# A change to a kernel

A Trainium2 kernel in Tile. Each change is traced through the code before it is run; then its result is given, and at the end why.

## The inputs

From the reference program:

~~~python
D_MODEL = 2048
BATCH = 1
SEQ = 256
DEPTH = 1
HEAD_DIM = 128
N_ATTN_HEADS = 8
ATTN_WIDTH = N_ATTN_HEADS * HEAD_DIM
MOBA_BLOCK = 256
MOBA_TOPK = 3
Q_CHUNK = 32
ROPE_THETA = 10000.0
SSM_WIDTH = D_MODEL // 2
SSM_GROUP = 16
SSM_GROUPS = SSM_WIDTH // SSM_GROUP
SSM_STATE = 64
FFN_HIDDEN = 5632
CONV_WIDTH = 3
N_BRANCHES = 2
N_MOD = 6
IN_WIDTH = 3 * ATTN_WIDTH + SSM_WIDTH + N_BRANCHES * D_MODEL
EPS = 1e-6
NEG_INF = -1e30
kernel_name = 'moba_s5_gated_hybrid_block'
~~~

The reference program's inputs, by name, type and shape:

~~~text
x: float32 [1, 256, 2048]
c: float32 [1, 2048]
positions: int32 [1, 256]
w_mod: float32 [1, 2048, 12288]
b_mod: float32 [1, 12288]
norm1_g: float32 [1, 2048]
w_in: float32 [1, 2048, 8192]
q_norm_g: float32 [1, 128]
k_norm_g: float32 [1, 128]
ssm_lambda_re: float32 [1, 64, 64]
ssm_lambda_im: float32 [1, 64, 64]
ssm_log_dt: float32 [1, 64]
ssm_b_re: float32 [1, 64, 64, 16]
ssm_b_im: float32 [1, 64, 64, 16]
ssm_c_re: float32 [1, 64, 16, 64]
ssm_c_im: float32 [1, 64, 16, 64]
ssm_d: float32 [1, 1024]
w_glu: float32 [1, 1024, 1024]
b_glu: float32 [1, 1024]
w_attn_br: float32 [1, 1024, 2048]
w_ssm_br: float32 [1, 1024, 2048]
w_out: float32 [1, 2048, 2048]
norm2_g: float32 [1, 2048]
w_up: float32 [1, 2048, 11264]
conv_w: float32 [1, 3, 11264]
conv_b: float32 [1, 11264]
w_down: float32 [1, 5632, 2048]
~~~

## The kernel

This version passes the check below.

~~~python
import math
from contextlib import ExitStack
import numpy as np
import concourse.bass as bass
import concourse.tile as tile
from concourse import mybir
from concourse._compat import with_exitstack
F32 = mybir.dt.float32
F32R = mybir.dt.float32r
BF16 = mybir.dt.bfloat16
I32 = mybir.dt.int32
AF = mybir.ActivationFunctionType
ALU = mybir.AluOpType
AX = mybir.AxisListType
PSUM = bass.MemoryType.PSUM
D = 2048
S = 256
H = 8
DH = 128
HID = 5632
EPS = 1e-6
NEG = -2.0 ** 100
RND = 12582912.0
def _parts(value, bits, n):
    out = []
    for i in range(n - 1):
        e = math.floor(math.log2(abs(value))) + 1
        q = 2.0 ** (e - bits)
        p = math.floor(value / q) * q
        out.append(p)
        value -= p
    out.append(float(np.float32(value)))
    return out
@with_exitstack
def block_kernel(ctx: ExitStack, tc: tile.TileContext, I, out):
    nc = tc.nc
    V, A, PE, DMA = nc.vector, nc.scalar, nc.tensor, nc.sync
    const = ctx.enter_context(tc.tile_pool(name="const", bufs=1))
    wp = ctx.enter_context(tc.tile_pool(name="wp", bufs=1))
    act = ctx.enter_context(tc.tile_pool(name="act", bufs=1))
    sm = ctx.enter_context(tc.tile_pool(name="sm", bufs=2))
    ps = ctx.enter_context(tc.tile_pool(name="ps", bufs=1, space=PSUM))
    def mm_tile(shape, name):
        return ps.tile(shape, F32, name=name, tag="mm", bufs=2)
    def bu_tile(shape, name):
        return ps.tile(shape, F32, name=name, tag="bu", bufs=1)
    def py_tile(shape, name):
        return ps.tile(shape, F32, name=name, tag="py", bufs=1)
    def m1_tile(shape, name):
        return ps.tile(shape, F32, name=name, tag="m1", bufs=1)
    def e8(name, dt=F32, shape=(128, 8, 256)):
        return act.tile(list(shape), dt, name=name, tag="e8", bufs=5)
    def pair(kind, c, name, dt=F32R):
        return act.tile([128, 2, 256], dt, name=name, tag=f"{kind}{c}", bufs=1)
    def pairs(kind, c0, n, name):
        tiles = [pair(kind, c, name) for c in range(c0, c0 + n)]
        return lambda k: tiles[k // 2][:, k % 2]
    def head(name, dt=F32):
        return act.tile([128, 256], dt, name=name, tag="head", bufs=16)
    def w4(name, shape, dt=F32):
        if int(np.prod(shape[1:])) > 512:
            return post.tile(list(shape), dt, name=name, tag="w8", bufs=2)
        return sm.tile(list(shape), dt, name=name, tag="w4", bufs=2)
    def wsrc(w, kb, c0):
        return w[kb, c0 // 512]
    CHUNKS = (2, 2, 4, 4, 4)
    EARLY = (2, 1, 1, 1, 1)
    RAW, MRAW, WB, RB = 5, 4, 3, 2
    FIRST = 2
    LATE = 6
    X_AT = (12, 17, 26, 30)
    R_SET, R_SCAN, R_SCAN2, R_QK, R_ATT = 0.9, 0.95, 1.6, 2.0, 2.2
    R_LAST, R_GAP, R_PAP, R_GLU, R_PPP, R_OUT, R_FFN = 1.0, 1.3, 1.3, 0.6, 0.4, 0.9, 0.34
    plan = []
    loaded = []
    place = {"load": 0}
    ring = {"w": lambda: wp.tile([128, 2, 512], F32, name="raw", tag="raw", bufs=RAW)}
    room = {"w": RAW, "mod": MRAW}
    held = {"w": 0, "mod": 0}
    def ring_of(i):
        return "mod" if plan[i][0] == "m" and "mod" in ring else "w"
    def load_next():
        kind, src, _ = plan[place["load"]]
        r = ring_of(place["load"])
        held[r] += 1
        raw = ring[r]()
        if r == "mod" and "lo" in place:
            V.tensor_copy(raw[:, 0, 0:1], place["lo"][:, 0, 0:1].bitcast(F32))
        flat = raw.rearrange("p a b -> p (a b)")
        DMA.dma_start(flat, src)
        loaded.append((raw, r))
        place["load"] += 1
    behind = {}
    def after(inst, earlier):
        tc.add_manual_dep(inst.ins, earlier.ins.name,
                          mybir.DependencyInfo(mybir.DependencyClass.NoSync, mybir.DependencyReason.DATA),
                          reason="order")
    def follow(inst):
        if "mod" in behind:
            after(inst, behind.pop("mod"))
    def unload(i):
        held[loaded[i][1]] -= 1
        loaded[i] = None
    def load_ahead():
        while place["load"] < len(plan):
            r = ring_of(place["load"])
            if held[r] >= room[r]:
                break
            load_next()
    def load_until(i):
        while place["load"] <= i and place["load"] < len(plan):
            load_next()
    bg = []
    agenda = {}
    clock = {"step": 0}
    def later(n, fn):
        agenda.setdefault(clock["step"] + n, []).append(fn)
    def spread(g, rate, first=False):
        bg.insert(0 if first else len(bg), [g, rate, 0.0])
    def run_bg():
        for entry in list(bg):
            entry[2] += entry[1]
            while entry[2] >= 1.0:
                entry[2] -= 1.0
                if next(entry[0], None) is None:
                    bg.remove(entry)
                    break
    def take_back(g):
        bg[:] = [entry for entry in bg if entry[0] is not g]
    def drain(g):
        for _ in g:
            pass
        take_back(g)
    hi_lo = {}
    def split_hi(i):
        hi = wp.tile([128, 2, 512], F32R, name="whi", tag="whi", bufs=WB)
        A.copy(hi, loaded[i][0])
        hi_lo[i] = [hi, None]
    def split_lo(i):
        lo = wp.tile([128, 2, 512], F32R, name="wlo", tag="wlo", bufs=WB)
        V.tensor_sub(lo, loaded[i][0], hi_lo[i][0].bitcast(F32))
        hi_lo[i][1] = lo
        place["lo"] = lo
        unload(i)
    weights = []
    done = {"plan": 0, "hi": 0}
    def add_weights(src, fn):
        weights.append(len(plan))
        plan.append(("w", src, fn))
    def add_mod(src, fn):
        plan.append(("m", src, fn))
    def split_ahead(n):
        while done["hi"] <= n + WB - 1 and done["hi"] < len(weights):
            load_until(weights[done["hi"]])
            split_hi(weights[done["hi"]])
            split_lo(weights[done["hi"]])
            done["hi"] += 1
    def go(end=None):
        while done["plan"] < (len(plan) if end is None else end):
            i = done["plan"]
            kind, _, fn = plan[i]
            if kind == "m":
                load_until(i)
                load_ahead()
                fn(loaded[i][0])
                unload(i)
                done["plan"] += 1
                continue
            split_ahead(weights.index(i, max(0, done["hi"] - 4)))
            load_ahead()
            fn(*hi_lo.pop(i))
            for f in agenda.pop(clock["step"], []):
                f()
            run_bg()
            clock["step"] += 1
            done["plan"] += 1
    def flush():
        while agenda:
            clock["step"] = min(agenda)
            for f in agenda.pop(clock["step"]):
                f()
    def chan_block(name, w, c0, kbs, act_hi, act_lo, post, k0=0, w0=None, seed=None, groups=None):
        st = {}
        def step(u, hi, lo):
            if u == 0:
                if groups:
                    st["m"] = []
                    for make, ms in zip((mm_tile, bu_tile, py_tile), groups):
                        part = make([128, len(ms), 256], name)
                        st["m"] += [part[:, i] for i in range(len(ms))]
                else:
                    st["p"] = mm_tile([128, 4, 256], name)
                    st["m"] = [st["p"][:, m] for m in range(4)]
                if seed is not None:
                    src = seed()
                    if isinstance(src, list):
                        for m in range(4):
                            A.copy(st["m"][m], src[m])
                    else:
                        A.copy(st["p"].rearrange("p a b -> p (a b)"), src)
            p = st["m"]
            starts = [ms[0] for ms in groups] if groups else (0, 2)
            for m in range(4):
                ms = slice(128 * m, 128 * m + 128)
                for k in range(2):
                    kk = k0 + 2 * u + k
                    first = u == 0 and k == 0 and seed is None
                    follow(PE.matmul(p[m], hi[:, k, ms], act_hi(kk), start=first and m in starts,
                                     stop=False, skip_group_check=True))
                    PE.matmul(p[m], hi[:, k, ms], act_lo(kk), start=False, stop=False,
                              skip_group_check=True)
                    PE.matmul(p[m], lo[:, k, ms], act_hi(kk), start=False,
                              stop=u == kbs - 1 and k == 1, skip_group_check=True)
                for ms in groups if groups and u == kbs - 1 else ():
                    if ms[-1] == m:
                        post(p, ms)
            if u == kbs - 1 and not groups:
                later(1, lambda: post(st["p"]))
        for u in range(kbs):
            add_weights(wsrc(w, (w0 if w0 is not None else k0 // 2) + u, c0),
                        lambda hi, lo, u=u: step(u, hi, lo))
    def tok_block(name, w, c0, kbs, act_hi, act_lo, post, k0=0, seed=None):
        st = {}
        def step(u, hi, lo):
            if u == 0:
                st["p"] = mm_tile([128, 2, 512], name)
                if seed is not None:
                    A.copy(st["p"], seed())
            p = st["p"]
            for k in range(2):
                kk = k0 + 2 * u + k
                for t in range(2):
                    ts = slice(128 * t, 128 * t + 128)
                    follow(PE.matmul(p[:, t], act_hi(kk)[:, ts], hi[:, k],
                                     start=u == 0 and k == 0 and seed is None, stop=False,
                                     skip_group_check=True))
                    PE.matmul(p[:, t], act_hi(kk)[:, ts], lo[:, k], start=False, stop=False,
                              skip_group_check=True)
                    PE.matmul(p[:, t], act_lo(kk)[:, ts], hi[:, k], start=False,
                              stop=(u == kbs - 1 and k == 1), skip_group_check=True)
            if u == kbs - 1:
                later(1, lambda: post(p))
        for u in range(kbs):
            add_weights(wsrc(w, k0 // 2 + u, c0), lambda hi, lo, u=u: step(u, hi, lo))
    G = nc.gpsimd
    p0 = const.tile([128, 272], F32, name="p0")
    p1 = const.tile([128, 496], F32, name="p1")
    HI, LO = [None] * 8, [None] * 8
    h_hi = lambda k: HI[k // 2][:, k % 2]
    h_lo = lambda k: LO[k // 2][:, k % 2]
    scr = e8("scr", shape=(128, 2048))
    used = [0]
    def take(*shape, dt=F32):
        size = int(np.prod(shape))
        a = scr[:, used[0]:used[0] + size]
        used[0] += size
        assert used[0] <= 2048
        a = a if dt == F32 else a.bitcast(dt)
        if len(shape) == 2:
            a = a.rearrange("p (a b) -> p a b", b=shape[1])
        return a
    A.dma_start(p0, I["p0"])
    xT = [pair("lo", c, "xT", F32) for c in range(8)]
    for c in range(8):
        DMA.dma_start(xT[c].rearrange("p a n -> p (a n)"), I["xT"][c])
    cpad = const.tile([128, 16, 32], F32, name="cpad")
    G.memset(cpad, 0.0)
    ones = const.tile([128, 128], F32, name="ones")
    G.memset(ones, 1.0)
    p2 = take(416)
    norm1_g, norm2_g, b_mod, ident = p0[:, 16:32], p0[:, 32:48], p0[:, 48:144], p0[:, 144:272]
    ssm_d, b_glu, conv_b = p1[:, 0:8], p1[:, 8:16], p1[:, 16:104]
    conv_w, mask = p1[:, 104:368].rearrange("p (i n) -> p i n", i=3), p1[:, 368:496]
    ident_b = const.tile([128, 128], BF16, name="ident_b")
    mask_b = const.tile([128, 128], BF16, name="mask_b")
    A.activation(cpad[:, :, 0], p0[:, 0:16], AF.Silu)
    def rsqrt(y, v, t):
        V.tensor_scalar(y.bitcast(I32), v.bitcast(I32), -0.5, 1597463007.0, op0=ALU.mult, op1=ALU.add)
        for _ in range(3):
            V.scalar_tensor_tensor(t, y, -0.5, y, op0=ALU.mult, op1=ALU.mult)
            V.tensor_mul(t, t, v)
            V.scalar_tensor_tensor(y, t, 1.5, y, op0=ALU.add, op1=ALU.mult)
    two_pi = 2.0 * math.pi
    def reduce_2pi(x, k):
        for period, parts in ((two_pi * 8192.0, _parts(two_pi * 8192.0, 8, 6)),
                              (two_pi, _parts(two_pi, 10, 4)),
                              (two_pi, _parts(two_pi, 10, 4))):
            V.tensor_scalar(k, x, 1.0 / period, RND, op0=ALU.mult, op1=ALU.add)
            V.tensor_scalar(k, k, RND, None, op0=ALU.subtract)
            for c in parts:
                V.scalar_tensor_tensor(x, k, -c, x, op0=ALU.mult, op1=ALU.add)
            yield 1
        V.tensor_scalar(x, x, math.pi, -math.pi, op0=ALU.min, op1=ALU.max)
    def sincos(s, c, x, k):
        V.scalar_tensor_tensor(k, x, -1.0, x, op0=ALU.mult, op1=ALU.max)
        V.tensor_scalar(k, k, -1.0, math.pi / 2, op0=ALU.mult, op1=ALU.add)
        A.activation(s, x, AF.Sin)
        A.activation(c, k, AF.Sin)
    def exp_exact(y, x, k, r, ki):
        V.tensor_scalar(x, x, 88.72, -100.0, op0=ALU.min, op1=ALU.max)
        V.tensor_scalar(k, x, 1.0 / math.log(2.0), RND, op0=ALU.mult, op1=ALU.add)
        V.tensor_scalar(k, k, RND, None, op0=ALU.subtract)
        l1, l2 = _parts(math.log(2.0), 16, 2)
        V.scalar_tensor_tensor(r, k, -l1, x, op0=ALU.mult, op1=ALU.add)
        V.scalar_tensor_tensor(r, k, -l2, r, op0=ALU.mult, op1=ALU.add)
        yield 1
        V.tensor_scalar(y, r, 1.0 / 40320.0, None, op0=ALU.mult)
        for i in range(7, 0, -1):
            V.scalar_tensor_tensor(y, y, 1.0 / math.factorial(i), r, op0=ALU.add, op1=ALU.mult)
        yield 1
        V.tensor_scalar(y, y, 1.0, None, op0=ALU.add)
        V.tensor_scalar(k, k, 126.0, 0.0, op0=ALU.add, op1=ALU.max)
        V.tensor_scalar(ki, k, 8388608.0, None, op0=ALU.mult)
        V.tensor_mul(y, y, ki.bitcast(F32))
        V.tensor_scalar(y, y, 2.0, None, op0=ALU.mult)
    def mod_block(part, k0, nk, finish, ps_tile, lag=0):
        st = {}
        n = 128 * nk
        per = 1024 // n
        def step(kb, raw):
            if kb == 0:
                st["p"] = ps_tile([128, n], "modp")
            raw = raw.rearrange("p a b -> p (a b)").rearrange("p (k n) -> p k n", n=n)
            for i in range(per):
                k = per * kb + i
                r0 = 32 * (k % 4)
                mm = PE.matmul(st["p"][r0:r0 + 32], cpad[:, k], raw[:, i], start=k < 4, stop=k >= 12,
                               tile_position=(0, r0))
                if "mod" in behind:
                    after(mm, behind["mod"])
                behind["mod"] = mm
            if kb == 16 // per - 1:
                rows = sm.tile([128, n], F32, name="rows", tag="rows", bufs=RB)
                A.copy(rows, st["p"])
                if lag:
                    later(lag, lambda: finish(rows))
                else:
                    finish(rows)
        at = 32 * (0, 1, 3, 4).index(part) + 8 * (k0 // 4) + 2 * (k0 % 4)
        parts = [(I["w_m"][at + kb], lambda raw, kb=kb: step(kb, raw)) for kb in range(16 // per)]
        size = max(1, 4 // per)
        return [parts[i:i + size] for i in range(0, len(parts), size)]
    def cols_of(rows, part, k0, nk, dst):
        p = m1_tile([128, nk, 128], "modt")
        for m in range(nk):
            PE.transpose(p[:, m], rows[:, 128 * m:128 * m + 128], ident)
        V.tensor_reduce(dst[:, k0:k0 + nk], p[:, :, 0:128:32], axis=AX.X, op=ALU.add)
        V.tensor_add(dst[:, k0:k0 + nk], dst[:, k0:k0 + nk], b_mod[:, 16 * part + k0:16 * part + k0 + nk])
    def gate_block(part, k0, nk, cb, dst):
        st = {}
        base = 16 * (part // 5)
        def step(k, half, raw):
            flat = raw.rearrange("p a b -> p (a b)")
            if k == 0 and half == 0:
                st["s"] = sm.tile([128, nk, 2], F32, name="gsum", tag="gsum")
                V.tensor_copy(st["s"].rearrange("p a b -> p (a b)"), rb[:, 0:2 * nk])
            sums = st["s"]
            V.scalar_tensor_tensor(flat, flat, 1.0, cb[:, 1024 * half:1024 * half + 1024], op0=ALU.mult,
                                   op1=ALU.mult, accum_out=sums[:, k, half:half + 1])
            if k == nk - 1 and half == 1:
                ks = slice(k0, k0 + nk)
                V.tensor_add(dst[:, ks], sums[:, :, 0], sums[:, :, 1])
                V.tensor_add(dst[:, ks], dst[:, ks], b_mod[:, 16 * part + k0:16 * part + k0 + nk])
        return [[(I["w_g"][base + k0 + k, half], lambda raw, k=k, half=half: step(k, half, raw))]
                for k in range(nk) for half in range(2)]
    def silu_rows(pool):
        cb = pool.tile([128, 2048], F32, name="cb")
        G.dma_start(cb, I["c"].to_broadcast([128, 2048]))
        A.activation(cb, cb, AF.Silu)
        return cb
    sh1 = const.tile([128, 16], F32, name="sh1")
    a1 = const.tile([128, 16], F32, name="a1")
    sh2 = const.tile([128, 16], F32, name="sh2")
    a2 = const.tile([128, 16], F32, name="a2")
    g1 = const.tile([128, 16], F32, name="g1")
    g2 = const.tile([128, 16], F32, name="g2")
    def scale_cols(dst, g, k0, nk):
        s = slice(k0, k0 + nk)
        V.scalar_tensor_tensor(dst[:, s], dst[:, s], 1.0, g[:, s], op0=ALU.add, op1=ALU.mult)
    rb = const.tile([128, 256], F32, name="rb")
    def squares(st, ks, src, lag=0):
        if ks[0] == 0:
            st["p"] = py_tile([128, 256], "sqs")
        sq = w4("sq", (128, len(ks), 256))
        A.activation(sq, src, AF.Square)
        def add():
            for i, k in enumerate(ks):
                r0 = 32 * (k % 4)
                PE.matmul(st["p"][r0:r0 + 32], ones[:, 0:32], sq[:, i], start=k < 4, stop=k >= 12,
                          tile_position=(0, r0))
        if lag:
            later(lag, add)
        else:
            add()
    def norm_rows(st, after=None):
        v2 = sm.tile([128, 2], F32, name="v2", tag="v2", bufs=1)
        r2 = sm.tile([128, 2], F32, name="r2", tag="r2", bufs=1)
        t2 = sm.tile([128, 2], F32, name="t2", tag="t2", bufs=1)
        sqs = w4("sqs", (128, 256))
        V.tensor_copy(sqs, st["p"])
        pv = py_tile([128, 2], "pv")
        for t in range(2):
            PE.matmul(pv[:, t:t + 1], sqs[:, 128 * t:128 * t + 128], ones[:, 0:1], start=True, stop=True)
        V.tensor_scalar(v2, pv, 1.0 / (32 * D), EPS, op0=ALU.mult, op1=ALU.add)
        rsqrt(r2, v2, t2)
        pr = py_tile([128, 256], "pr")
        dg = w4("dg", (128, 2, 128))
        if after is not None:
            V.tensor_copy(dg[:, 0, 0:1], after)
        for t in range(2):
            V.tensor_scalar(dg[:, t], ident, r2[:, t:t + 1], None, op0=ALU.mult)
            PE.matmul(pr[:, 128 * t:128 * t + 128], ones, dg[:, t], start=True, stop=True)
        V.tensor_copy(rb, pr)
    def modulate(c, src, a, sh):
        t = w4("t", (128, 2, 256))
        for i in range(2):
            k = 2 * c + i
            V.scalar_tensor_tensor(t[:, i], src[:, i], a[:, k:k + 1], rb, op0=ALU.mult, op1=ALU.mult)
        HI[c], LO[c] = pair("hi", c, "hi"), pair("lo", c, "lo")
        for i in range(2):
            k = 2 * c + i
            A.activation(HI[c][:, i], t[:, i], AF.Identity, bias=sh[:, k:k + 1])
            V.scalar_tensor_tensor(LO[c][:, i], t[:, i], sh[:, k:k + 1], HI[c][:, i].bitcast(F32),
                                   op0=ALU.add, op1=ALU.subtract)
    def make_h(k0, nk):
        for c in range(k0 // 2, (k0 + nk) // 2):
            modulate(c, xT[c], a1, sh1)
    def mod1(k0, nk):
        def sc(rows):
            cols_of(rows, 1, k0, nk, a1)
            scale_cols(a1, norm1_g, k0, nk)
            place["a1"] = k0
        def sh(rows):
            cols_of(rows, 0, k0, nk, sh1)
            make_h(k0, nk)
        return mod_block(1, k0, nk, sc, m1_tile) + mod_block(0, k0, nk, sh, bu_tile)
    ssm_ctx = ExitStack()
    sp = ssm_ctx.enter_context(tc.tile_pool(name="ssm", bufs=1))
    Z = {}
    def s4(name, shape=(128, 2, 2, 256)):
        return sp.tile(list(shape), F32, name=name, tag="s4", bufs=6)
    def setup():
        def hold(elem):
            V.tensor_copy(elem, a1[:, place["a1"]:place["a1"] + 1])
        pos_i = take(2, dt=I32)
        G.dma_start(pos_i, I["positions"])
        V.tensor_copy(p2[:, 0:1], rb[:, 0:1])
        G.dma_start(p2, I["p2"])
        lr, li, ld = p2[:, 0:32], p2[:, 32:64], p2[:, 64:96]
        gq = p2[:, 96:352].rearrange("p (i n) -> p i n", i=2)
        inv = p2[:, 352:416]
        mag = sp.tile([128, 32], F32, name="z_mag")
        Z["mag"] = mag
        x, k, cos, sin, t, cre, cim, den = (take(32) for _ in range(8))
        ki = take(32, dt=I32)
        pos = take(2)
        ang, kk = take(2, 64), take(2, 64)
        cs = [take(2, 64) for i in range(2)]
        bt = s4("bt", (128, 2, 16, 32))
        b12 = s4("b12", (128, 2, 16, 32))
        Z["cre"] = sp.tile([128, 8, 128], F32, name="z_c0")
        Z["cim"] = sp.tile([128, 8, 128], F32, name="z_c1")
        hold(bt[:, 0, 0, 0:1])
        G.dma_start(bt, I["ssm_b"])
        yield 1
        while place["a1"] == 0:
            yield 1
        hold(pos[:, 0:1])
        V.tensor_copy(pos, pos_i)
        for h in range(2):
            V.tensor_scalar(ang[:, h], inv, pos[:, h:h + 1], None, op0=ALU.mult)
        yield 1
        yield from reduce_2pi(ang, kk)
        yield 1
        hold(cre[:, 0:1])
        V.tensor_copy(cre, ld)
        yield from exp_exact(den, cre, k, t, ki)
        V.tensor_mul(x, lr, den)
        V.tensor_mul(cos, li, den)
        yield 1
        yield from exp_exact(mag, x, k, t, ki)
        yield 1
        yield from reduce_2pi(cos, k)
        V.tensor_copy(x, cos)
        yield 1
        sincos(cs[0], cs[1], ang, kk)
        sincos(sin, cos, x, k)
        V.tensor_mul(den, lr, lr)
        V.tensor_mul(t, li, li)
        V.tensor_add(den, den, t)
        V.reciprocal(den, den)
        yield 1
        V.tensor_mul(x, mag, cos)
        V.tensor_scalar(x, x, 1.0, None, op0=ALU.subtract)
        V.tensor_mul(k, mag, sin)
        yield 1
        V.tensor_mul(cre, x, lr)
        V.tensor_mul(t, k, li)
        V.tensor_add(cre, cre, t)
        V.tensor_mul(cre, cre, den)
        V.tensor_mul(cim, k, lr)
        V.tensor_mul(t, x, li)
        V.tensor_sub(cim, cim, t)
        V.tensor_mul(cim, cim, den)
        yield 1
        for i in range(2):
            ta = const.tile([128, 2, 128], F32, name=f"ta{i}")
            tb = const.tile([128, 2, 128], F32, name=f"tb{i}")
            ga = gq[:, i:i + 1, 0:64].to_broadcast([128, 2, 64])
            gb = gq[:, i:i + 1, 64:128].to_broadcast([128, 2, 64])
            V.tensor_mul(ta[:, :, 0:64], cs[1], ga)
            V.tensor_mul(ta[:, :, 64:128], cs[1], gb)
            V.scalar_tensor_tensor(tb[:, :, 0:64], cs[0], -1.0, gb, op0=ALU.mult, op1=ALU.mult)
            V.tensor_mul(tb[:, :, 64:128], cs[0], ga)
            Z["tab", i] = (ta, tb)
            yield 1
        pw = take(2, 32)
        tw = [take(32, 8), take(32, 8)]
        def square():
            t0, t1 = tw[0][:, :, 0], tw[1][:, :, 0]
            V.tensor_mul(t0, pw[:, 0], pw[:, 0])
            V.tensor_mul(t1, pw[:, 1], pw[:, 1])
            V.scalar_tensor_tensor(pw[:, 1], pw[:, 0], 2.0, pw[:, 1], op0=ALU.mult, op1=ALU.mult)
            V.tensor_sub(pw[:, 0], t0, t1)
        def table(c, s):
            V.memset(c[:, :, 0], 1.0)
            V.memset(s[:, :, 0], 0.0)
            n = 1
            while n < 16:
                t0, t1 = tw[0][:, :, 0:n], tw[1][:, :, 0:n]
                bc = pw[:, 0, :, None].to_broadcast([128, 32, n])
                bs = pw[:, 1, :, None].to_broadcast([128, 32, n])
                V.tensor_mul(t0, c[:, :, 0:n], bc)
                V.tensor_mul(t1, s[:, :, 0:n], bs)
                V.tensor_sub(c[:, :, n:2 * n], t0, t1)
                yield 1
                V.tensor_mul(t0, c[:, :, 0:n], bs)
                V.tensor_mul(t1, s[:, :, 0:n], bc)
                V.tensor_add(s[:, :, n:2 * n], t0, t1)
                square()
                n *= 2
                yield 1
        for n in ("rc", "rs", "ns", "gc", "gs"):
            Z[n] = sp.tile([128, 32, 16], F32, name="z_" + n)
        Z["m16"] = sp.tile([128, 32], F32, name="z_m16")
        hold(pw[:, 0, 0:1])
        V.tensor_copy(pw[:, 0], cos)
        V.tensor_copy(pw[:, 1], sin)
        yield from table(Z["rc"], Z["rs"])
        hold(Z["gc"][:, 0, 1:2])
        yield from table(Z["gc"], Z["gs"])
        V.tensor_scalar(Z["ns"], Z["rs"], -1.0, None, op0=ALU.mult)
        m16 = Z["m16"]
        V.tensor_mul(m16, mag, mag)
        for _ in range(3):
            V.tensor_mul(m16, m16, m16)
        yield 1
        for dst, n in ((p1, "p1"), (Z["cre"], "c_re"), (Z["cim"], "c_im")):
            hold(dst[:, 0, 0:1] if n != "p1" else dst[:, 0:1])
            G.dma_start(dst, I[n])
        A.copy(ident_b, ident)
        A.copy(mask_b, mask)
        crb = cre[:, None, :].to_broadcast([128, 16, 32])
        cib = cim[:, None, :].to_broadcast([128, 16, 32])
        Z["b"] = []
        bx2 = [s4("bx", (128, 32, 2, 16)) for i in range(2)]
        for bx in bx2:
            G.memset(bx, 0.0)
        hold(b12[:, 0, 0, 0:1])
        for i in range(2):
            b1, b2 = b12[:, 0], b12[:, 1]
            V.tensor_mul(b1, bt[:, i], crb)
            V.tensor_mul(b2, bt[:, 1 - i], cib)
            if i == 0:
                V.tensor_sub(b1, b1, b2)
            else:
                V.tensor_add(b1, b1, b2)
            bx = bx2[i]
            for g in range(2):
                gs = slice(64 * g, 64 * g + 64)
                V.tensor_scalar(bx[gs, :, g], b1[gs].rearrange("p h t -> p t h"), 1.0 - 2.0 * i, None,
                                op0=ALU.mult)
            yield 1
        for i in range(2):
            dst = sp.tile([128, 8, 128], F32, name=f"z_b{i}")
            for q in range(2):
                p = py_tile([128, 4, 128], "bxp")
                for m in range(4):
                    t = 4 * (4 * q + m)
                    PE.transpose(p[:, m], bx2[i][:, t:t + 4].rearrange("p a b c -> p (a b c)"), ident)
                A.copy(dst[:, 4 * q:4 * q + 4], p)
                yield 1
            Z["b"].append(dst)
    def ssm_scan(u):
        st = {}
        kept = {}
        def enter(n):
            ct, b = divmod(n, 2)
            st["bu"] = bu_tile([128, 2, 2, 256], "bu")
            for t in range(2):
                r0 = 64 * b + 32 * t
                for i in range(2):
                    PE.matmul(st["bu"][:, t, i], Z["b"][i][r0:r0 + 32, ct], u[r0:r0 + 32, ct],
                              start=True, stop=True, tile_position=(r0, 0))
        def leave(ct):
            st["py"] = py = py_tile([128, 256], "py")
            for j, (cn, half, i) in enumerate((("cre", 0, 0), ("cre", 1, 1), ("cim", 1, 0), ("cim", 0, 1))):
                for b in range(2):
                    for t in range(2):
                        r0 = 64 * b + 32 * t
                        PE.matmul(py[r0:r0 + 32], Z[cn][:, ct, r0:r0 + 32], kept[2 * ct + b][half][:, t, i],
                                  start=j == 0, stop=j == 3, tile_position=(0, r0))
        def finish(ct):
            V.scalar_tensor_tensor(u[:, ct], u[:, ct], ssm_d[:, ct:ct + 1], st["py"],
                                   op0=ALU.mult, op1=ALU.add)
            A.activation(u[:, ct], u[:, ct], AF.Gelu_apprx_tanh)
        four = lambda a: a.rearrange("p t i (c s) -> p t (i c) s", s=16)
        flat = lambda a: a.rearrange("p t i n -> p (t i n)")
        half = lambda a, i: a[:, :, i].rearrange("p t (c s) -> p t c s", s=16)
        ends = lambda a: a.rearrange("p t i (c s) -> p i t c s", s=16)
        dec = sp.tile([128, 1024], F32, name="dec")
        dec4 = dec.rearrange("p (t r s) -> p t r s", t=2, s=16)
        G.memset(dec, 0.0)
        enter(0)
        yield 1
        for n in range(16):
            tt = slice(2 * n, 2 * n + 2)
            bu = st["bu"]
            w, x = kept[n] = [s4("w"), s4("x")]
            A.copy(dec4[:, :, :, 1:16], Z["mag"][:, tt, None, None].to_broadcast([128, 2, 32, 15]))
            full = lambda a: Z[a][:, tt, None, :].to_broadcast([128, 2, 32, 16])
            tab = lambda a: Z[a][:, tt, None, :].to_broadcast([128, 2, 16, 16])
            def scan(dst):
                V.tensor_tensor_scan(flat(dst), dec, flat(w), 0.0, op0=ALU.mult, op1=ALU.add)
            V.tensor_mul(four(w), four(bu), full("rc"))
            V.tensor_mul(half(x, 0), half(bu, 1), tab("ns"))
            V.tensor_mul(half(x, 1), half(bu, 0), tab("rs"))
            yield 1
            if n and n % 2 == 0:
                leave(n // 2 - 1)
            if n < 15:
                enter(n + 1)
            V.tensor_add(w, w, x)
            yield 1
            scan(x)
            e = ends(x)[:, :, :, :, 15]
            f1, f2, f3 = (sp.tile([128, 2, 2, 16], F32, name="f" + k, tag="f" + k, bufs=1) for k in "123")
            g = lambda a: Z[a][:, None, tt, :].to_broadcast([128, 2, 2, 16])
            V.tensor_mul(f1, e, g("gc"))
            V.tensor_mul(f2, e, g("gs"))
            V.tensor_sub(f1[:, 0], f1[:, 0], f2[:, 1])
            V.tensor_add(f1[:, 1], f1[:, 1], f2[:, 0])
            for t in range(2):
                m16 = Z["m16"][:, 2 * n + t:2 * n + t + 1].to_broadcast([128, 16])
                for i in range(2):
                    V.tensor_tensor_scan(f2[:, i, t], m16, f1[:, i, t], 0.0, op0=ALU.mult, op1=ALU.add)
            yield 1
            V.tensor_mul(f2, f2, Z["mag"][:, None, tt, None].to_broadcast([128, 2, 2, 16]))
            gm = lambda a: Z[a][:, None, tt, 1:16].to_broadcast([128, 2, 2, 15])
            V.tensor_mul(f1[:, :, :, 0:15], f2[:, :, :, 0:15], gm("gc"))
            V.tensor_mul(f3[:, :, :, 0:15], f2[:, :, :, 0:15], gm("gs"))
            V.tensor_add(f1[:, 0, :, 0:15], f1[:, 0, :, 0:15], f3[:, 1, :, 0:15])
            V.tensor_sub(f1[:, 1, :, 0:15], f1[:, 1, :, 0:15], f3[:, 0, :, 0:15])
            w0 = ends(w)[:, :, :, 1:16, 0]
            V.tensor_add(w0, w0, f1[:, :, :, 0:15])
            if n and n % 2 == 0:
                finish(n // 2 - 1)
            yield 1
            scan(w)
            yield 1
            V.tensor_mul(half(x, 0), half(w, 0), tab("ns"))
            V.tensor_mul(half(x, 1), half(w, 1), tab("rs"))
            V.tensor_mul(four(w), four(w), full("rc"))
            yield 1
        yield 1
        leave(7)
        yield 1
        finish(7)
    rq = sm.tile([128, 2, 8], F32, name="rq", tag="rq", bufs=1)
    def qk_finish(raw, i, dst):
        ta, tb = Z["tab", i]
        s16 = sm.tile([128, 2, 8], F32, name="s16", tag="s16", bufs=1)
        r16 = rq if i == 0 else sm.tile([128, 2, 8], F32, name="r16", tag="r16", bufs=1)
        t16 = sm.tile([128, 2, 8], F32, name="t16", tag="t16", bufs=1)
        r4 = raw.rearrange("p t (h d) -> p t h d", d=128)
        junk = w4("junk", (128, 128))
        for t in range(2):
            for h in range(8):
                A.activation(junk, r4[:, t, h], AF.Square, accum_out=s16[:, t, h:h + 1])
        yield 1
        V.tensor_scalar(s16, s16, 1.0 / DH, EPS, op0=ALU.mult, op1=ALU.add)
        rsqrt(r16, s16, t16)
        if i == 0:
            V.tensor_scalar(rq, rq, DH ** -0.5, None, op0=ALU.mult)
        yield 1
        lo, hi = slice(0, 64), slice(64, 128)
        for b in range(2):
            bt = lambda a, s: a[:, :, None, s].to_broadcast([128, 2, 2, s.stop - s.start])
            for hs in (slice(4 * b, 4 * b + 2), slice(4 * b + 2, 4 * b + 4)):
                qb = w4("qb", (128, 2, 2, 128))
                V.tensor_mul(qb[:, :, :, lo], r4[:, :, hs, hi], bt(tb, lo))
                V.tensor_mul(qb[:, :, :, hi], r4[:, :, hs, lo], bt(tb, hi))
                V.tensor_mul(r4[:, :, hs], r4[:, :, hs], bt(ta, slice(0, 128)))
                V.tensor_add(r4[:, :, hs], r4[:, :, hs], qb)
                yield 1
            if i == 1:
                for t in range(2):
                    for h in range(4 * b, 4 * b + 4):
                        A.activation(r4[:, t, h], r4[:, t, h], AF.Copy, scale=r16[:, t, h:h + 1])
            yield 1
            for c in range(2):
                pt = m1_tile([128, 2, 256], "qt")
                for h in range(2):
                    for t in range(2):
                        PE.transpose(pt[:, h, 128 * t:128 * t + 128], r4[:, t, 4 * b + 2 * c + h], ident)
                for h in range(2):
                    dst.append(head("qkT"))
                    A.copy(dst[-1], pt[:, h])
                yield 1
    def attention(qT, kT, v, ya):
        cut = (slice(0, 128), slice(128, 384))
        for h in range(H):
            sc = m1_tile([128, 384], "sc")
            PE.matmul(sc[:, 0:128], qT[h][:, 0:128], kT[h][:, 0:128], start=True, stop=False)
            PE.matmul(sc[:, 0:128], ident_b, mask_b, start=False, stop=True)
            PE.matmul(sc[:, 128:384], qT[h][:, 128:256], kT[h], start=True, stop=False)
            PE.matmul(sc[:, 256:384], ident_b, mask_b, start=False, stop=True)
            yield 1
            e = w4("e", (128, 384))
            mx = sm.tile([128, 2], F32, name="mx", tag="mx")
            l = sm.tile([128, 2], F32, name="l", tag="l")
            for t in range(2):
                V.tensor_reduce(mx[:, t:t + 1], sc[:, cut[t]], axis=AX.X, op=ALU.max)
            V.scalar_tensor_tensor(mx, mx, -1.0, rq[:, :, h], op0=ALU.mult, op1=ALU.mult)
            for t in range(2):
                A.activation(e[:, cut[t]], sc[:, cut[t]], AF.Exp, bias=mx[:, t:t + 1],
                             scale=rq[:, t, h:h + 1], accum_out=l[:, t:t + 1])
            yield 1
            V.reciprocal(l, l)
            for t in range(2):
                A.activation(e[:, cut[t]], e[:, cut[t]], AF.Copy, scale=l[:, t:t + 1])
            yield 1
            yield 1
            pt = m1_tile([128, 384], "pt")
            for i in range(3):
                PE.transpose(pt[:, 128 * i:128 * i + 128], e[:, 128 * i:128 * i + 128], ident)
            et = w4("et", (128, 384))
            A.copy(et, pt)
            yield 1
            yield 1
            po = m1_tile([128, 256], "po")
            hs = slice(128 * h, 128 * h + 128)
            PE.matmul(po, v[:, 0, hs], et[:, 0:256], start=True, stop=False)
            PE.matmul(po[:, 128:256], v[:, 1, hs], et[:, 256:384], start=False, stop=True)
            ya[0].append(head("yhi", F32R))
            ya[1].append(head("ylo", F32R))
            A.copy(ya[0][h], po)
            V.tensor_sub(ya[1][h], po, ya[0][h].bitcast(F32))
            yield 1
            yield 1
    mods = []
    def with_mods(add, n):
        before, wb = len(plan), len(weights)
        add()
        items = plan[before:]
        del plan[before:]
        del weights[wb:]
        for item in items:
            weights.append(len(plan))
            plan.append(item)
            place["mod"] = place.get("mod", 0.0) + n
            while mods and place["mod"] >= len(mods[0]):
                place["mod"] -= len(mods[0])
                next_mod()
            if not mods:
                place["mod"] = min(place["mod"], 1.0)
    def next_mod():
        for part in mods.pop(0):
            add_mod(*part)
    def all_mods():
        while mods:
            next_mod()
    def parts_of(units):
        return sum(len(unit) for unit in units)
    chunks, k0 = [], 0
    for nk in CHUNKS:
        chunks.append((k0, nk))
        k0 += nk
    m0 = mod1(*chunks[0])
    mods += m0[:len(m0) // 2]
    all_mods()
    go()
    st1 = {}
    for q in range(8):
        squares(st1, range(2 * q, 2 * q + 2), xT[q])
    norm_rows(st1, a1[:, 0:1])
    mods += m0[len(m0) // 2:]
    all_mods()
    go()
    set_gen = setup()
    spread(set_gen, R_SET)
    w_in = I["w_in"]
    accs = {}
    sums = {}
    def part(key, b):
        if key == "u":
            return accs[key][:, 1024 * b:1024 * b + 1024]
        return accs[key].rearrange("p (t n) -> p t n", t=2)[:, :, 512 * b:512 * b + 512]
    def gather(key, b, c, p, seeded):
        if c == 0 and b == 0:
            accs[key] = e8(key, shape=(128, 2048))
        if key == "u":
            p = p.rearrange("p a b -> p (a b)")
        if c == 0 or seeded:
            A.copy(part(key, b), p)
        else:
            V.tensor_add(part(key, b), part(key, b), p)
        if c == len(CHUNKS) - 1 and b == 1:
            finished(key)
    gens = {}
    def finished(key):
        if key == "u":
            uT = accs["u"].rearrange("p (c n) -> p c n", c=8)
            gens["uT"] = uT
            gens["scan"] = ssm_scan(uT)
            spread(gens["scan"], R_SCAN)
        if key == "k":
            gens["kT"] = []
            gens["kf"] = qk_finish(accs["k"].rearrange("p (t n) -> p t n", t=2), 1, gens["kT"])
            spread(gens["kf"], R_QK, True)
        if key == "q":
            drain(gens["kf"])
            gens["qT"] = []
            gens["qf"] = qk_finish(accs["q"].rearrange("p (t n) -> p t n", t=2), 0, gens["qT"])
            spread(gens["qf"], R_QK, True)
        if key == "v":
            def attn():
                yield from gens["qf"]
                gens["ya"] = [[], []]
                yield from attention(gens["qT"], gens["kT"], accs["v"].rearrange("p (t n) -> p t n", t=2),
                                     gens["ya"])
            take_back(gens["qf"])
            gens["attn"] = attn()
            spread(gens["attn"], R_ATT, True)
    def mod2(j):
        lag = int(j < 3)
        def sc(rows):
            cols_of(rows, 4, 4 * j, 4, a2)
            scale_cols(a2, norm2_g, 4 * j, 4)
        return (mod_block(4, 4 * j, 4, sc, m1_tile, lag)
                + mod_block(3, 4 * j, 4, lambda rows: cols_of(rows, 3, 4 * j, 4, sh2),
                            m1_tile if j < 3 else bu_tile, lag))
    sig_s = [None, None]
    def sig_post(b, p):
        if b % 2 == 0:
            sig_s[b // 2] = e8("sig_s")
        A.activation(sig_s[b // 2][:, 4 * (b % 2):4 * (b % 2) + 4], p, AF.Sigmoid)
    def keep(b, p):
        if b not in sums:
            sums[b] = [head("gsum") for m in range(4)]
        for m in range(4):
            A.copy(sums[b][m], p[:, m])
    cols = {"u": 3072, "k": 1024, "q": 0, "v": 2048}
    last = len(chunks) - 1
    for c, (k0, nk) in enumerate(chunks):
        place["mod"] = 0.0
        if c < last:
            mods += mod1(*chunks[c + 1])
            rate = parts_of(mods) / (4 * nk - 2.0 + nk // 2 * EARLY[c])
        else:
            drain(set_gen)
            mods += mod2(0)
            rate = R_LAST
        for key in "ukgqv" if c == last else "ukqvg":
            for b in range(2 if key != "g" else EARLY[c]):
                def add():
                    if key == "g":
                        chan_block("gep", w_in, 6144 + 512 * b, nk // 2, h_hi, h_lo,
                                   lambda p, b=b, c=c: sig_post(b, p) if c == last else keep(b, p), k0=k0,
                                   seed=(lambda b=b: sums[b]) if c else None)
                        return
                    seeded = c > 0
                    (chan_block if key == "u" else tok_block)(
                        key + "p", w_in, cols[key] + 512 * b, nk // 2, h_hi, h_lo,
                        lambda p, key=key, b=b, c=c: gather(key, b, c, p, seeded), k0=k0,
                        seed=(lambda key=key, b=b: part(key, b)) if seeded else None)
                with_mods(add, rate)
        all_mods()
        go()
    mA = [None, None]
    place["mod"] = 0.0
    for j in range(1, 4):
        mods += mod2(j)
    late = mods[len(mods) - LATE:]
    del mods[len(mods) - LATE:]
    w_a, w_s, w_glu = I["w_attn_br"], I["w_ssm_br"], I["w_glu"]
    def ga_post(b, p):
        if b % 2 == 0:
            mA[b // 2] = e8("mA")
        A.activation(mA[b // 2][:, 4 * (b % 2):4 * (b % 2) + 4], p, AF.Sigmoid)
    def pa_post(b, p):
        ms = slice(4 * (b % 2), 4 * (b % 2) + 4)
        V.tensor_mul(mA[b // 2][:, ms], mA[b // 2][:, ms], p)
    split = {}
    def two_parts(names, k, src):
        A.copy(split[names[0]](k), src)
        V.tensor_sub(split[names[1]](k), src, split[names[0]](k).bitcast(F32))
    uT = gens["uT"]
    for b in range(EARLY[last], 4):
        d = sum(nk for nk, n in zip(CHUNKS, EARLY) if b < n)
        chan_block("gsp", w_in, 6144 + 512 * b, 8 - d // 2, h_hi, h_lo, lambda p, b=b: sig_post(b, p), k0=d,
                   seed=(lambda b=b: sums[b]) if d else None)
    go()
    for entry in bg:
        if entry[0] is gens["scan"]:
            entry[1] = R_SCAN2
    for b in range(4):
        with_mods(lambda: chan_block("gap", w_in, 4096 + 512 * b, 8, h_hi, h_lo, lambda p, b=b: ga_post(b, p)),
                  R_GAP if b else 0.0)
        go()
    drain(gens["attn"])
    ya = gens["ya"]
    for b in range(4):
        with_mods(lambda: chan_block("pap", w_a, 512 * b, 4, lambda k: ya[0][k], lambda k: ya[1][k],
                                     lambda p, b=b: pa_post(b, p)), R_PAP)
        go()
    flush()
    drain(gens["scan"])
    split["yh"], split["yl"] = pairs("hi", 0, 4, "yh"), pairs("hi", 4, 4, "yl")
    for ct in range(8):
        two_parts(("yh", "yl"), ct, uT[:, ct])
    ssm_ctx.close()
    post = ctx.enter_context(tc.tile_pool(name="post", bufs=1))
    ring["mod"] = lambda: post.tile([128, 2, 512], F32, name="mraw", tag="mraw", bufs=MRAW)
    split["sh"], split["sl"] = pairs("lo", 0, 4, "ysh"), pairs("lo", 4, 4, "ysl")
    cb = silu_rows(post)
    def glu_post(b, p):
        sg4 = w4("sg", (128, 4, 256))
        for m in range(4):
            ct = 4 * b + m
            sg = sg4[:, m]
            A.activation(sg, p[:, m], AF.Sigmoid, bias=b_glu[:, ct:ct + 1])
            V.tensor_mul(sg, sg, uT[:, ct])
            two_parts(("sh", "sl"), ct, sg)
    rest, mods[:] = list(mods), []
    parts = [m for j in range(4) for m in gate_block(2, 4 * j, 4, cb, g1)]
    while parts or rest:
        mods += parts[:4] + rest[:1]
        parts, rest = parts[4:], rest[1:]
    merged = {}
    def pp_post(b, p):
        if b == 0:
            merged["h0"], merged["l0"] = pairs("hi", 0, 4, "mh"), pairs("hi", 4, 4, "ml")
        if b == 2:
            merged["h1"], merged["l1"] = e8("mh", F32R), e8("ml", F32R)
        ms = slice(4 * (b % 2), 4 * (b % 2) + 4)
        t = w4("mt", (128, 4, 256))
        V.tensor_mul(t, p, sig_s[b // 2][:, ms])
        V.tensor_add(t, t, mA[b // 2][:, ms])
        for m in range(4) if b < 2 else ():
            split.update(mh=merged["h0"], ml=merged["l0"])
            two_parts(("mh", "ml"), 4 * b + m, t[:, m])
        if b >= 2:
            A.copy(merged["h1"][:, ms], t)
            V.tensor_sub(merged["l1"][:, ms], t, merged["h1"][:, ms].bitcast(F32))
    m_hi = lambda k: merged["h0"](k) if k < 8 else merged["h1"][:, k - 8]
    m_lo = lambda k: merged["l0"](k) if k < 8 else merged["l1"][:, k - 8]
    x2 = []
    def load_x(i):
        if i % 2 == 0:
            x2.append(e8("x2"))
        s = slice(4 * (i % 2), 4 * (i % 2) + 4)
        G.dma_start(x2[i // 2][:, s].rearrange("p (c a) n -> p c (a n)", a=2),
                    I["xT"][2 * i:2 * i + 2].rearrange("c p n -> p c n"))
    for b in range(2):
        with_mods(lambda: chan_block("glup", w_glu, 512 * b, 4, split["yh"], split["yl"],
                                     lambda p, b=b: glu_post(b, p)), R_GLU)
    for b in range(4):
        with_mods(lambda: chan_block("ppp", w_s, 512 * b, 4, split["sh"], split["sl"],
                                     lambda p, b=b: pp_post(b, p)), R_PPP)
    base = clock["step"]
    for i, n in enumerate(X_AT):
        agenda.setdefault(base + n, []).append(lambda i=i: load_x(i))
    go()
    st2 = {}
    def out_post(b, p, ms=(0, 1, 2, 3)):
        for m in ms:
            k = 4 * b + m
            V.scalar_tensor_tensor(x2[k // 8][:, k % 8], p[m] if len(ms) < 4 else p[:, m], g1[:, k:k + 1],
                                   x2[k // 8][:, k % 8], op0=ALU.mult, op1=ALU.add)
        k = 4 * b + ms[0]
        squares(st2, range(k, k + len(ms)), x2[k // 8][:, k % 8:k % 8 + len(ms)], 2 if len(ms) == 4 else 0)
    for b in range(4):
        with_mods(lambda: chan_block("outp", I["w_out"], 512 * b, 8, m_hi, m_lo,
                                     lambda p, ms=(0, 1, 2, 3), b=b: out_post(b, p, ms),
                                     groups=((0, 1), (2, 3)) if b == 3 else None), R_OUT)
        go()
    all_mods()
    go()
    flush()
    norm_rows(st2)
    mods += late
    all_mods()
    go()
    w_up, w_down = I["w_up"], I["w_down"]
    for j in range(4):
        mods += gate_block(5, 4 * j, 4, cb, g2)
    def conv(p, dst, m, ct):
        A.activation(dst, p[:, m], AF.Identity, bias=conv_b[:, ct:ct + 1], scale=conv_w[:, 2, ct:ct + 1])
        V.scalar_tensor_tensor(dst[:, 1:256], p[:, m, 0:255], conv_w[:, 1, ct:ct + 1], dst[:, 1:256],
                               op0=ALU.mult, op1=ALU.add)
        V.scalar_tensor_tensor(dst[:, 2:256], p[:, m, 0:254], conv_w[:, 0, ct:ct + 1], dst[:, 2:256],
                               op0=ALU.mult, op1=ALU.add)
    gates, gx = {}, {}
    def gate_post(j, p):
        gates[j] = post.tile([128, 4, 256], F32, name="gate", tag="gate", bufs=2)
        for m in range(4):
            conv(p, gates[j][:, m], m, 44 + 4 * j + m)
            A.activation(gates[j][:, m], gates[j][:, m], AF.Silu)
    def val_post(j, n, p):
        val = post.tile([128, 4, 256], F32, name="val", tag="val", bufs=1)
        if n in (3, 4):
            rows = [[head("gh", F32R), head("gl", F32R)] for m in range(4)]
            gx[j] = lambda i, m: rows[m][i]
        else:
            g = e8("g", F32R, (128, 2, 4, 256)) if n < 3 else post.tile([128, 2, 4, 256], F32R, name="g", tag="g")
            gx[j] = lambda i, m: g[:, i, m]
        for m in range(4):
            conv(p, val[:, m], m, 4 * j + m)
            V.tensor_mul(val[:, m], val[:, m], gates[j][:, m])
            A.copy(gx[j](0, m), val[:, m])
            V.tensor_sub(gx[j](1, m), val[:, m], gx[j](0, m).bitcast(F32))
    osrc = out.rearrange("(k p) n -> p k n", p=128)
    def down_post(hf, b, p, ms=(0, 1, 2, 3)):
        for m in ms:
            k = 4 * b + m
            xk = x2[k // 8][:, k % 8]
            V.scalar_tensor_tensor(xk, p[m] if len(ms) < 4 else p[:, m], g2[:, k:k + 1], xk,
                                   op0=ALU.mult, op1=ALU.add)
        if hf == 1:
            k, n = 4 * b + ms[0], len(ms)
            DMA.dma_start(osrc[:, k:k + n], x2[k // 8][:, k % 8:k % 8 + n])
    def up_pair(j, n):
        with_mods(lambda: chan_block("gp", w_up, HID + 512 * j, 8, h_hi, h_lo, lambda p: gate_post(j, p)), R_FFN)
        with_mods(lambda: chan_block("vp", w_up, 512 * j, 8, h_hi, h_lo, lambda p: val_post(j, n, p)), R_FFN)
    up_pair(0, 0)
    split_ahead(done["hi"])
    def modulate2(cs):
        for c in cs:
            modulate(c, x2[c // 4][:, 2 * (c % 4):2 * (c % 4) + 2], a2, sh2)
            yield 1
    drain(modulate2(range(FIRST)))
    spread(modulate2(range(FIRST, 8)), 1.0, True)
    for hf, (j0, j1) in enumerate(((0, 6), (6, 11))):
        for j in range(max(j0, 1), j1):
            up_pair(j, j - j0)
        all_mods()
        for b in range(4):
            chan_block("dp", w_down, 512 * b, 2 * (j1 - j0),
                      lambda k: gx[k // 4](0, k % 4), lambda k: gx[k // 4](1, k % 4),
                      lambda p, ms=(0, 1, 2, 3), hf=hf, b=b: down_post(hf, b, p, ms), k0=4 * j0,
                      groups=((0, 1), (2,), (3,)) if hf == 1 and b == 3 else None)
    go()
    flush()
_WEIGHTS = ['w_in', 'w_glu', 'w_attn_br', 'w_ssm_br', 'w_out', 'w_up', 'w_down']
def arrange(inputs):
    a = {n: np.asarray(v) for n, v in inputs.items()}
    cols = lambda v: v.reshape(-1, 128).T
    states = lambda v: v.reshape(32, 128).T
    every = lambda v: np.broadcast_to(v.reshape(1, -1), (128, v.size))
    tri = np.where(np.arange(128)[None, :] <= np.arange(128)[:, None], 0.0, NEG)
    half = DH // 2
    inv = 10000.0 ** (-np.arange(half) / half)
    pack = lambda parts: np.ascontiguousarray(np.concatenate([p.astype(np.float32) for p in parts], axis=1))
    tiles = lambda w: w.reshape(w.shape[0] // 256, 2, 128, -1, 512).transpose(0, 3, 2, 1, 4)
    w_mod = a["w_mod"][0].reshape(D, 6, D)
    w_m = []
    for part in (0, 1, 3, 4):
        w = w_mod[:, part]
        t = tiles(w).swapaxes(0, 1).reshape(4, 8, 128, 1024)
        if part < 2:
            pairs = w[:, 0:512].reshape(4, 4, 128, 2, 256).transpose(3, 0, 2, 1, 4)
            t = np.concatenate([pairs.reshape(1, 8, 128, 1024), t[1:]])
        w_m.append(t.reshape(32, 128, 1024))
    c_pad = []
    for n in ("ssm_c_re", "ssm_c_im"):
        c = a[n].reshape(8, 8, 16, 64)
        z = np.zeros((2, 64, 8, 8, 16), np.float32)
        for d in range(2):
            z[d, :, :, d::2] = c[:, d::2].transpose(3, 0, 1, 2)
        c_pad.append(z.reshape(128, 8, 128))
    b = np.stack([a[n].reshape(32, 2, 64, 16) for n in ("ssm_b_re", "ssm_b_im")])
    given = {
        "xT": a["x"].reshape(S, 8, 2, 128).transpose(1, 3, 2, 0).reshape(8, 128, 512),
        "c": a["c"],
        "positions": a["positions"].reshape(2, 128).T,
        "w_m": np.concatenate(w_m),
        "w_g": np.concatenate([w_mod[:, 2].T, w_mod[:, 5].T]).reshape(32, 128, 2, 1024).swapaxes(1, 2),
        "p0": pack([cols(a["c"]), cols(a["norm1_g"]), cols(a["norm2_g"]), cols(a["b_mod"]), np.eye(128)]),
        "p1": pack([cols(a["ssm_d"]), cols(a["b_glu"]), cols(a["conv_b"]),
                    *(cols(a["conv_w"][0, i]) for i in range(3)), tri]),
        "p2": pack([states(a["ssm_lambda_re"]), states(a["ssm_lambda_im"]),
                    np.repeat(a["ssm_log_dt"].reshape(32, 2), 64, axis=1).T,
                    every(a["q_norm_g"]), every(a["k_norm_g"]), every(inv)]),
        "ssm_b": b.transpose(2, 3, 0, 4, 1).reshape(128, 2, 16, 32),
        "c_re": c_pad[0],
        "c_im": c_pad[1],
    }
    for n in _WEIGHTS:
        w = a[n][0]
        given[n] = tiles(w).reshape(w.shape[0] // 256, w.shape[1] // 512, 128, 1024)
    return {n: np.ascontiguousarray(v) for n, v in given.items()}
def kernel(**inputs):
    import concourse.bacc as _bacc
    from concourse.bass_utils import run_bass_kernel_spmd as _run
    nc = _bacc.Bacc("TRN2", target_bir_lowering=False, num_devices=1)
    arrays, aps = {}, {}
    for name, a in arrange(inputs).items():
        arrays[f"in_{name}_dram"] = a
        aps[name] = nc.dram_tensor(f"in_{name}_dram", a.shape, mybir.dt.from_np(a.dtype),
                                   kind="ExternalInput").ap()
    out = nc.dram_tensor("out_0_dram", (D, S), F32, kind="ExternalOutput").ap()
    with tile.TileContext(nc) as tc:
        block_kernel(tc, aps, out)
    r = _run(nc, [arrays], core_ids=[0])
    return np.ascontiguousarray(r.results[0]["out_0_dram"].T).reshape(1, S, D)
~~~

## The check

Each version is built for the chip and then run in the instruction-level simulator with its race detector on. The run must end, and the outputs must be finite and agree with the reference within bounds. A version can fail by a data race, a semaphore race, a deadlock, NaN or inf, wrong values, a read of memory that it has not written, or a refusal by the build. The simulator fills memory that was never written with NaN and refuses most reads of bytes that still belong to an earlier tile. Tile gives a tile its slot at its first write; tiles of one tag take their slots in the order in which the code first writes them, while other ready work may be reordered; a deadlock over slots is found when the kernel is built. The race detector takes semaphore waits and drains, with what follows from them, as order. Queue order serves between TensorE's matmuls and transposes, except in the row-tile case below; on another engine it does not order a compute instruction's write after an earlier compute instruction's read, whatever the distance. It also counts as data races, when nothing orders them, two engines on one PSUM bank and 32-partition quadrant, reads included; two matmuls from different row tiles of one tiling mode into one bank and quadrant; and two Pool instructions in which different Q7 cores both read or both write the same 16 partitions, the cores being counted from each operand's start partition. A wait on an engine's compute instruction covers its earlier compute instructions. Most reads of SBUF or PSUM bytes last written under another tensor's name are refused, padding included.

## Change 1, to the kernel above

~~~diff
--- before.py
+++ after.py
@@ -67,7 +67,7 @@
     EARLY = (2, 1, 1, 1, 1)
     RAW, MRAW, WB, RB = 5, 4, 3, 2
     FIRST = 2
-    LATE = 6
+    LATE = 2
     X_AT = (12, 17, 26, 30)
     R_SET, R_SCAN, R_SCAN2, R_QK, R_ATT = 0.9, 0.95, 1.6, 2.0, 2.2
     R_LAST, R_GAP, R_PAP, R_GLU, R_PPP, R_OUT, R_FFN = 1.0, 1.3, 1.3, 0.6, 0.4, 0.9, 0.34
~~~

### Trace

1. The diff has one hunk: `LATE = 6` becomes `LATE = 2`. It changes `late = mods[len(mods) - LATE:]` and the `del` after it, and so which parts of `mod2(1..3)` run before `norm_rows(st2)`. The PSUM tags concerned are "m1" and "bu", each with bufs=1. No shape or index changes.

2. Units: `mod_block` with nk=4 has n=512, per=1024//512=2, 8 parts and size=4//2=2, so it gives 4 units of 2 parts. `mod2(j)` is 8 units: 0-3 for a2 in `m1_tile`, 4-7 for sh2. For j=3 the sh2 tile is `m1_tile if j < 3 else bu_tile`, so it takes "bu". Three calls give units 0..23, where 16-19 are a2 j=3 and 20-23 are sh2 j=3.
   Before: units 18..23 are late, and the block split across the gap is a2 in "m1". After: units 22 and 23 are late, and the split block is sh2 in "bu".

3. Where do units 16..21 land? `place["mod"]` starts at 0. "gap" b=0 adds 0.0, b=1..3 give 24 items at 1.3 (31.2 parts, 15 units), and "pap" gives 16 items at 1.3. Unit 16 needs 34 parts, item 27. Unit 19 needs 40 parts, item 31. Unit 20 needs 42 parts, item 33, and unit 21 needs 44 parts, item 34. Items 33 and 34 lie in "pap" b=2, so both units are issued there. Half of sh2 j=3 is accumulated (kb 0..3, k 0..7), and `rows` is copied only at kb==7, a late part.

4. Does "m1" suffer? `drain(gens["attn"])` precedes "pap", so attention is done with "m1". The lagged `cols_of` of mod2(2) sh2 comes from unit 15 (32 parts, item 25) and fires at item 27, before that item's mods, so before unit 16 opens "m1". Unit 19 closes a2 with lag 0, and `cols_of` takes "m1" after `rows` has read it. That side closes.

5. Does the scan still want "bu" after item 33? The scan has about 99 yields. Roughly 36 items at 0.95 give 34, then 32 "gap" items at 1.6 bring it to about 85. The last `enter(15)` is near yield 87, early in "pap". It comes before the sh2 block opens, so the scan does not collide on this count.

6. Who asks for "bu" next? `out` b=3 passes `groups=((0, 1), (2, 3))`, and `zip((mm_tile, bu_tile, py_tile), groups)` makes its second part a `bu_tile`. Its first write is the m=2 matmul at u=0. The single "bu" slot belongs to `modp`, first written in "pap" b=2, whose release needs all its accessors, including the matmuls of units 22 and 23 and the `A.copy(rows, st["p"])`. Those are added only by `mods += late`, after `norm_rows(st2)`.

7. Could the scheduler run the late matmuls first, as ready work? They read raws loaded in `load_next`. By then "mod" is in `ring`, so each load is preceded by `V.tensor_copy(raw[:, 0, 0:1], place["lo"][:, 0, 0:1]...)`. `late` enters the plan after the `go()` of out b=3, so `place["lo"]` is the lo of that block's u=7. Tag "wlo" has WB=2, so that lo needs the slot of u=5's lo. This slot is freed only after `PE.matmul(p[m], lo[:, k, ms], ...)` at u=5 for m=2 and 3, which write the waiting "bu" tile.

8. The ring closes: out b=3 m=2 waits for `modp`'s release; that waits for late matmuls; those wait for their raw DMA and the copy before it; the copy waits for the u=7 lo; that waits for the u=5 matmuls into the same "bu" tile. Reordering cannot break it.

9. Was the old order free of this? With LATE=6 the open tile was in "m1". Glu, ppp and outp use "mm", "bu" and "py", `gate_block` uses no PSUM, and sh2 j=3 opened "bu" after out b=3. The cycle is new.

10. Other places: `scale_cols` for a2 simply runs earlier, and `rows` has two slots. Nothing there fails sooner. The forecast is a slot deadlock on "bu", certain on every schedule and found when the kernel is built.

Verdict before the run: it deadlocks (chance of passing: 3 in 100).

### Result

The version deadlocked.

~~~text
DeadlockException: Deadlock detected!
Tile whi_8076 (needed by I-8077, InstTensorCopy from kernel.py::137) is waiting for a slot of tag 'whi' (without tag= or offset=, a tile's tag is its name) of pool 'wp' (bufs=3); all of that tag's slots are held by whi_8018, whi_8024, whi_8030.
Tile outp_8045 (needed by I-8058, InstMatmult from kernel.py::208) is waiting for a slot of tag 'bu' of pool 'ps' (bufs=1); all of that tag's slots are held by modp_6073.
Tile raw_8335 (needed by I-8336, InstDMACopy from kernel.py::90) is waiting for a slot of tag 'raw' (without tag= or offset=, a tile's tag is its name) of pool 'wp' (bufs=5); all of that tag's slots are held by raw_8034, raw_8036, raw_8038, raw_8040, raw_8042.
If the tiles on a line above must be live at the same time, raise bufs= for their tag or give some of them another tag.
  line 1123, in kernel: with tile.TileContext(nc) as tc:
~~~

## Trying a fix

Steps 6 to 8 found this fault: `outp_8045` is the second part of out b=3, waiting at `I-8058` for the only "bu" slot, which `modp_6073`, the split sh2 j=3 block, holds. The "whi" and "raw" lines are the queue behind it. The repair opens that block in "m1".

~~~diff
--- before.py
+++ after.py
@@ -850,5 +850,5 @@
         return (mod_block(4, 4 * j, 4, sc, m1_tile, lag)
                 + mod_block(3, 4 * j, 4, lambda rows: cols_of(rows, 3, 4 * j, 4, sh2),
-                            m1_tile if j < 3 else bu_tile, lag))
+                            m1_tile, lag))
     sig_s = [None, None]
     def sig_post(b, p):
~~~

With `LATE = 2` kept, sh2 j=3 stays open in "m1" while glu, ppp, outp, gates and `norm_rows` use only "mm", "bu" and "py". The a2 j=3 block and its `cols_of` finish with "m1" before unit 20, and attention is drained. The tile is one bank, as for the other blocks, so PSUM does not grow. The remaining risk is an unseen slot or ordering fault later on, judged small because the old a2 j=3 block was held the same way. Chance of passing: 90 in 100.

The patched version passed the check.

The run confirms that with `m1_tile` for the j=3 `sh2` block the kernel builds and passes with `LATE = 2` kept; it was not run on a chip. The patch cures the fault: the split block no longer holds "bu" across out b=3. It gives up one overlap: the j=3 `sh2` matmuls now wait until `cols_of` of the j=3 a2 block has left the only "m1" slot.

## Why change 1 failed

The deciding rule is Tile's slot rule: a tag's slot frees only after all accessors of its tile. The check's text gives the order of first writes, and the message names the tile that still holds the slot. Before the change `LATE = 6` split the a2 block in "m1", which no block between the halves uses, and the j=3 `sh2` block opened "bu" only after out b=3.

On a chip. The build stops while the instructions are being ordered, so no program exists and nothing reaches a chip.

The trace in hindsight. Steps 6 to 8 decided it: the half-finished `modp` in "bu", the late matmuls tied to out b=3's last lo, and the closed ring. Step 7 is false in 'Tag "wlo" has WB=2': `RAW, MRAW, WB, RB = 5, 4, 3, 2` gives WB=3, so u=7's lo needs the slot of u=4, not u=5. Step 8 repeats it in "the copy waits for the u=7 lo; that waits for the u=5 matmuls"; it is u=4. Those matmuls also write the second part, so the ring holds. Recounts of units 16 to 21 (items 27 to 34) and of the 99 scan yields agree. The result confirms that "bu" was held by a `modp`, and that reordering did not free it. The patched version bears out step 9's point that "m1" is free between the halves.

To carry over. When a constant moves the point where a list of deferred work is cut, find which accumulation block the cut now splits, which PSUM tag that block keeps open, whether any block issued between its halves asks for the same tag while no slot of it is free, and whether the second half in turn depends on that block's work. Only then is the ring closed; a second half that is independent can still run first and free the slot.
